# A change to a kernel

A Trainium2 kernel in raw Bass. Each change is traced through the code before it is run; then its result is given, and at the end why.

## The inputs

From the reference program:

~~~python
D_MODEL = 1024
BATCH = 1
SEQ = 256
DEPTH = 1
MIX_WIDTH = 512
N_BRANCH = 4
MLA_HEADS = 8
QK_NOPE = 64
QK_ROPE = 32
V_HEAD = 64
Q_LORA = 384
KV_LORA = 256
ROPE_THETA = 10000.0
Q_BLOCK = 128
POOL_WINDOWS = (2, 4, 8, 16)
POOL_GROUP = MIX_WIDTH // 4
SSD_HEADS = 8
SSD_HEADDIM = 64
SSD_GROUPS = 2
SSD_STATE = 64
SSD_CHUNK = 128
CONV_WIDTH = 4
SSD_XBC = SSD_HEADS * SSD_HEADDIM + 2 * SSD_GROUPS * SSD_STATE
LRU_BLOCKS = 8
LRU_BLOCK = MIX_WIDTH // LRU_BLOCKS
LRU_C = 8.0
D_FF = 4 * D_MODEL
PLE_DIM = 256
EPS = 1e-6
SPLIT_SIZES = (Q_LORA, KV_LORA, QK_ROPE,
               MIX_WIDTH,
               MIX_WIDTH, SSD_XBC, SSD_HEADS,
               MIX_WIDTH, MIX_WIDTH,
               N_BRANCH * D_MODEL)
IN_COLS = sum(SPLIT_SIZES)
DEPTH_2 = 2
HEAD_DIM = 64
N_HEADS = D_MODEL // HEAD_DIM
ATTN_WIDTH = N_HEADS * HEAD_DIM
ATTN_SCALE = HEAD_DIM ** -0.5
N_MIXERS = 4
ROW_CHUNK = 128
REL_BUCKETS = 32
REL_MAX_DIST = 2048
SB_CLIP = 60.0
NSA_KV_HEADS = 4
def setup_inputs(seed=0):
    out = dict(first_inputs(seed))
    for name, value in second_inputs(seed + 1).items():
        if name != "x":
            out[name + "_2"] = value
    return out
def setup_inputs(seed=0):
    import zlib
    import numpy as np
    out = dict(_drawn_inputs(seed))
    spreads = {}
    factors = {'q_norm': 8.0,
     'kv_norm': 2.879,
     'lru_b_a': 60.42,
     'lru_b_i': 30.833,
     'g_ple': 4.548,
     'rel_table_2': 6.982,
     'ln2_g_2': 8.77,
     'ln2_b_2': 11.67,
     'ssd_conv_b': 4.332}
    for name, (base, spread) in spreads.items():
        noise = np.random.default_rng([zlib.crc32(name.encode()), seed]).standard_normal(out[name].shape)
        drawn = base * np.exp(spread * noise) if base else spread * noise
        out[name] = jnp.asarray(drawn.astype(out[name].dtype))
    for name, factor in factors.items():
        out[name] = (out[name] * factor).astype(out[name].dtype)
    return out
~~~

## The kernel

This version passes the check below. Parts that the changes do not touch are left out, as marked.

~~~python
from contextlib import ExitStack
import numpy as np
import concourse.bass as bass
from concourse import mybir
F32 = mybir.dt.float32
BF16 = mybir.dt.bfloat16
F16 = mybir.dt.float16
I32 = mybir.dt.int32
ALU = mybir.AluOpType
ACT = mybir.ActivationFunctionType
AX = mybir.AxisListType
P = 128
S = 256
T = S // P
D = 1024
KD = D // P
MIX = 512
KM = MIX // P
# ... lines 19 to 27 left out
NE = 16
DE = 256
H2 = 16
# ... lines 31 to 36 left out
W_POW, A_POW = 2.0 ** 8, 2.0 ** 3
SUM_POW = W_POW * A_POW
# ... lines 39 to 43 left out
FF0, DIL0, DOUT0, MOE0, SBI0, SBO0, MOE1 = 24, 43, 61, 63, 87, 93, 95
# ... lines 45 to 70 left out
EXPERT_AT = {x: i for i, x in enumerate(EXPERT_HALVES)}
# ... lines 72 to 139 left out
def build(nc, a, out):
    ctx = ExitStack()
    with ctx:
        sems = {}
        def sig(name):
            if name not in sems:
                sems[name] = ctx.enter_context(nc.semaphore(name))
            return sems[name]
# ... lines 148 to 164 left out
        ps = ctx.enter_context(nc.psum_tensor("ps", [P, 8, 512], F32))
# ... lines 166 to 253 left out
        act16 = hilo(actw)
        sbq16 = hilo(arena[:, 2048:4096])
# ... lines 256 to 271 left out
        q2T = u_q2.rearrange("p (g c s) -> p g c s", g=3, c=KD)
        k2T = take(3 * KD * S).rearrange("p (g c s) -> p g c s", g=3, c=KD)
        v2 = take(3 * T * D).rearrange("p (g t n) -> p g t n", g=3, t=T)
# ... lines 275 to 295 left out
        sb_z, sb_l = sb_sets[0::2], sb_sets[1::2]
        at[0] = 0
        aT_hi, aT_lo = (half(take(KD * S // 2)).rearrange("p (k s) -> p k s", k=KD) for _ in range(2))
# ... lines 299 to 341 left out
        def _(sp):
            def place(h):
                kn, c = HSHAPE[h]
                return w_ring[:, h % RING, 0:kn * c].rearrange("p (k n) -> p k n", k=kn)
# ... lines 346 to 348 left out
            def halves(n, w, c0):
                k0 = 0
                for h in (2 * n, 2 * n + 1):
                    kn, c = HSHAPE[h]
                    place_free(h)
                    sp.dma_start(place(h), w[:, k0:k0 + kn, c0:c0 + c]).then_inc(sig(f"w_landed{h % RING}"), 16)
                    k0 += kn
# ... lines 356 to 401 left out
            sp.dma_start(ln_gb[:, 0, :], bcast(a["g_final"], D)).then_inc(sig("ld_gb"), 16)
# ... lines 403 to 408 left out
            for i in range(8):
                halves(32 + i, a["w_ff2"][0, 512 * i:512 * i + 512, :].rearrange("(k p) n -> p k n", p=P), 0)
# ... lines 411 to 413 left out
            spread = bass.AP(tensor=rel_dram.tensor, offset=1, ap=[[1, P], [384, H2], [1, S]])
            sp.dma_start(rel_spread, spread).then_inc(sig("ld_spread"), 16)
            halves(40, a["w_ple"].rearrange("o (k p) n -> (o p) k n", p=P), 0)
            w = a["w_ple_gate"].rearrange("o (k p) n -> (o p) k n", p=P)
            halves(41, w, 0)
            halves(42, w, 512)
            w = a["dil_w_in_2"].rearrange("o (k p) n -> (o p) k n", p=P)
            def dil_group(g):
                for s in range(6):
# ... lines 423 to 429 stand in the diff
            def gb(m):
                layer, name = m // 2, ("ln1", "ln2")[m % 2]
                sp.wait_ge(sig("x_full"), m + 1)
                if m == 0:
                    sp.wait_ge(sig("dil_pv"), KD)
                sp.dma_start(ln_gb[:, 0, :], bcast(a[name + "_g_2"], D, layer * D)).then_inc(sig("ld_gb"), 16)
                sp.dma_start(ln_gb[:, 1, :], bcast(a[name + "_b_2"], D, layer * D)).then_inc(sig("ld_gb"), 16)
            def experts(layer, n0, gains=None):
# ... lines 438 to 479 left out
            halves(DOUT0, w, 0)
            halves(DOUT0 + 1, w, 512)
            experts(0, MOE0, 0)
# ... lines 483 to 489 stand in the diff
            halves(SBO0 + 1, w, 512)
            experts(1, MOE1)
            gb(3)
# ... lines 493 to 498 left out
        def _(pool):
# ... lines 500 to 533 left out
            for h in range(H2):
                if h == 2:
                    pool.wait_ge(sig("w_lo"), 2 * DOUT0 + 3)
# ... lines 537 to 540 left out
            for m in range(4):
                rsqrt_tiles(6 + m)
                if m < 3:
                    pool.wait_ge(sig("ld_gb"), 16 + 32 * (m + 1))
                    pool.wait_ge(sig(("w_lo", "qkv_out", "w_lo")[m]), (2 * MOE0 + 8, 22, 2 * MOE1 + 8)[m])
# ... lines 546 to 550 left out
        def _(pe):
            def weights(h, later=0):
                pe.wait_ge(sig("w_lo"), h + 1 + later)
                return operands(h)
# ... lines 555 to 560 left out
            def idle_turns(n, bank):
                for _ in range(n):
                    pe.matmul(ps[:, bank, :], zero16[:, 0:P], zero16[:, :], start=True, stop=True)
# ... lines 564 to 571 left out
            def turn_tile(i, t):
                pe.wait_ge(sig(f"xn{t}_ready"), i + 1)
                for k in range(KD):
                    ins = pe.transpose(ps[:, TURN_BANKS[i][t] + k // 4, (k % 4) * P:(k % 4 + 1) * P],
                                       x_norm[:, t, k * P:(k + 1) * P], ident)
                    if k % 2:
                        ins.then_inc(sig("xp_pe"), 1)
            def tile_ready(i):
                return lambda t, b: pe.wait_ge(sig("xp_dve"), 4 * i + 2 * t + b + 1)
            def gemm_tok(n, bank, cols, turn=None, mid=None):
                for b in range(2):
                    if turn is not None:
                        pe.wait_ge(sig("xp_dve"), 4 * turn + 2 + 2 * b)
                    w_h, w_l = weights(2 * n + b)
                    for t in range(T):
                        hi, lo = slice(t * P, (t + 1) * P), slice(S + t * P, S + (t + 1) * P)
                        for k in range(4):
                            kk = 4 * b + k
# ... lines 590 to 595 left out
            def gemm_tiles(n, banks, ready, aT=act16, later=0, mid=None):
                for t in range(T):
                    hi, lo = slice(t * P, (t + 1) * P), slice(S + t * P, S + (t + 1) * P)
                    for s in range(2):
                        for b in range(2):
# ... lines 601 to 603 left out
                            w_h, w_l = operands(h) if t else weights(h, later)
                            for k in range(4):
                                kk = 4 * b + k
# ... lines 607 to 611 left out
                            elif s and b:
                                ins.then_inc(sig("first_tile"), 1)
                            if mid and (t, s, b) in mid:
                                mid[t, s, b]()
            def gemm_T(n, bank, chunks, between=None):
                for b in range(2):
                    w_h, w_l = weights(2 * n + b)
                    for c in range(chunks):
                        o, cols = (c % 2) * S, slice(c * P, (c + 1) * P)
                        for k in range(4):
                            kk = 4 * b + k
                            for i, (v, u) in enumerate(((w_h, 0), (w_h, S), (w_l, 0))):
                                ins = pe.matmul(ps[:, bank + c // 2, o:o + S], v[:, k, cols], act16[:, kk, u:u + S],
                                                start=(kk + i + c % 2 == 0), stop=(kk == KD - 1 and i == 2),
                                                skip_group_check=True)
# ... lines 627 to 644 left out
            for k in range(5):
                src, kk = (cq, k) if k < 3 else (ckv, k - 3)
# ... lines 647 to 667 left out
            for b, k0, kn in ((0, 0, 2), (1, 2, 1)):
                w_h, w_l = weights(10 + b)
                for t in range(T):
                    hi, lo = slice(t * P, (t + 1) * P), slice(S + t * P, S + (t + 1) * P)
                    for h in range(2):
                        c = slice(h * 384, (h + 1) * 384)
                        for k in range(kn):
                            for i, (u, v) in enumerate(((hi, w_h), (hi, w_l), (lo, w_h))):
                                ins = pe.matmul(ps[:, 4 + 2 * t + h, 0:384], cT[:, k0 + k, u], v[:, k, c],
                                                start=(k0 + k + i == 0), stop=(k0 + k == 2 and i == 2),
                                                skip_group_check=True)
# ... lines 679 to 689 left out
            for b in range(2):
                w_h, w_l = weights(14 + b)
# ... lines 692 to 811 left out
            def branch(i, yT, b, t):
                w_h, w_l = weights(2 * (18 + i) + b)
                hi, lo = slice(t * P, (t + 1) * P), slice(S + t * P, S + (t + 1) * P)
                for k in range(2):
                    kk = 2 * b + k
# ... lines 817 to 846 left out
            def split_T(n, aT, bank, ready, later=0):
                for b in range(2):
                    ready(b)
                    w_h, w_l = weights(2 * n + b, later)
                    for c in range(4):
                        for k in range(4):
                            kk = 4 * b + k
                            cols = slice(c * P, (c + 1) * P)
                            pe.matmul(ps[:, bank + c, :], w_h[:, k, cols], aT[:, kk, :], start=(kk == 0), stop=False,
                                      skip_group_check=True)
                            ins = pe.matmul(ps[:, bank + c, 0:S], w_l[:, k, cols], aT[:, kk, 0:S], start=False,
                                            stop=(kk == KD - 1), skip_group_check=True)
                    ins.then_inc(sig("w_used"), 1)
# ... lines 860 to 869 left out
            def ff2(i, b, t, made=False):
                w_h, w_l = (operands if made else weights)(2 * (FF0 + 8 + i) + b)
                for k in range(2):
                    kk = KM * i + 2 * b + k
# ... lines 874 to 880 left out
            for i in range(6):
# ... lines 882 to 885 left out
                if i == 0:
                    pe.wait_ge(sig("ff1_out"), 8)
                    pe.wait_ge(sig("ld_rel"), 48)
                    pe.matmul(ps[0:H2, 5, 0:384], rel_tab, onehot, start=True, stop=True).then_inc(sig("rel_pe"), 1)
# ... lines 890 to 895 left out
            ins.then_inc(sig("first_tile"), 1)
            for i in (6, 7):
                for b in range(2):
                    ff2(i, b, 1, True).then_inc(sig("w_used"), 1)
                if i == 6:
                    pe.wait_ge(sig("pT"), 1)
                    pe.wait_ge(sig("rel_row"), 1)
                    turn_tile(3, 0)
            for t in range(T):
                if t:
                    pe.wait_ge(sig("x_res"), 2)
                for b in range(2):
                    w_h, w_l = operands(80 + b) if t else weights(80 + b)
                    hi, lo = slice(t * P, (t + 1) * P), slice(S + t * P, S + (t + 1) * P)
                    for i, (u, v) in enumerate(((hi, w_h), (hi, w_l), (lo, w_h))):
                        for h in range(2):
                            ins = pe.matmul(ps[:, 2 * t + h, :], pT[:, b, u], v[:, 0, h * 512:(h + 1) * 512],
                                            start=(b + i == 0), stop=(b == 1 and i == 2), skip_group_check=True)
# ... lines 914 to 920 stand in the diff
                    ready(t, b)
# ... lines 922 to 932 stand in the diff
                for j, g in ((0, 2), (1, 1), (0, 0), (1, 2), (0, 1), (1, 0)):
                    r, o = slice(64 * j, 64 * j + 64), 768 * j + S * g
                    if (j, g) == (1, 0):
                        pe.wait_ge(sig("dil_shared"), m + 1)
                    ins = pe.matmul(ps[:, 2 + o // 512, o % 512:o % 512 + S], q2T[r, g, m, P:S], k2T[r, g, m, :],
                                    start=True, stop=True)
                    if (j, g) == (0, 2):
                        ins.then_inc(sig("dil_shared"), 1)
                ins.then_inc(sig("dil_late"), 1)
            def dil_early(m):
                if m:
                    pe.wait_ge(sig("dil_max"), 3 * m)
                for g in range(3):
                    for j in range(2):
                        r = slice(64 * j, 64 * j + 64)
                        ins = pe.matmul(ps[:, j, g * P:(g + 1) * P], q2T[r, g, m, 0:P], k2T[r, g, m, 0:P],
                                        start=True, stop=True)
                ins.then_inc(sig("dil_early"), 1)
            def dil_turn(m, i):
                j, r = i // 3, i % 3
                pe.wait_ge(sig("dil_exp"), 4 * m + 1 + j + (2 if r == 0 else 0))
# ... lines 954 to 963 left out
            def dil_spread(m):
# ... lines 965 to 969 left out
                for t in range(T):
                    for j, r, _ in heads(m):
                        c = 8 * (m % 2) + 4 + (2 if t == 0 else 0) + j
                        ins = pe.matmul(ps[r, 7, S + t * P:S + (t + 1) * P], den[:, c:c + 1].broadcast_to([P, 64]), ident,
                                        start=(t == 0), stop=(t == 1), skip_group_check=True)
                ins.then_inc(sig("dil_r"), 1)
            def dil_pv(m):
# ... lines 977 to 981 left out
                for g in range(3):
                    for kt in range(2):
                        for j, r, c in heads(m):
                            o = g * S + kt * P
                            pe.matmul(ps[r, 7, P:S], v2[:, g, kt, c], dil_e1[m % 3][j][:, o:o + P],
                                      start=(g + kt == 0), stop=(g + kt == 3), skip_group_check=True)
                    for j, r, c in heads(m):
# ... lines 989 to 1000 stand in the diff
            def dil_o_ready(t, b):
                pe.wait_ge(sig("dil_lo"), KD // 2 * (b + 1))
            gemm_tiles(DOUT0, (0, 2), dil_o_ready, mid={(1, 0, 1): lambda: turn_tile(5, 0)})
            def experts(layer, n0, turn):
                def router(t):
                    for k in range(KD):
                        ins = pe.matmul(ps[:, 5, t * NE:(t + 1) * NE], rowsT[:, k, t * P:(t + 1) * P], router_w[:, k, :],
                                        start=(k == 0), stop=(k == KD - 1))
                    return ins
                def products(bank, u_h, u_l, kk, c, w_h, w_l, k):
                    for m, (u, v) in enumerate(((u_h, w_h), (u_h, w_l), (u_l, w_h))):
                        ins = pe.matmul(ps[:, bank, :], u[:, kk, c], v[:, k, :],
                                        start=(kk + m == 0), stop=(kk == KD - 1 and m == 2))
                    return ins
                def gate_up(j, b, t, made=False, part=(0, 1)):
                    for i in part:
                        h = 2 * n0 + EXPERT_AT["up", j, b, i]
                        w_h, w_l = operands(h) if made else weights(h)
# ... lines 1019 to 1022 left out
                def gate_up_few(j, b):
                    c = block_of(j)
                    for i in range(2):
                        w_h, w_l = weights(2 * n0 + EXPERT_AT["up", j, b, i])
# ... lines 1027 to 1047 left out
                def down_few(b, j):
# ... lines 1049 to 1051 left out
                    w_h, w_l = weights(2 * n0 + EXPERT_AT["down", j, b])
                    for f in range(2):
                        c = slice(f * P, (f + 1) * P)
                        for m, (u, v) in enumerate(((hT_hi, w_h), (hT_hi, w_l), (hT_lo, w_h))):
                            for h in range(2):
                                ins = pe.matmul(ps[:, 6 + h, :], u[:, b, c], v[:, f, h * 512:(h + 1) * 512],
                                                start=(b + f + m == 0), stop=(b == 1 and f == 1 and m == 2),
                                                skip_group_check=True)
# ... lines 1060 to 1067 left out
                def down(b, j, tiles=(0, 1)):
                    last = b == 1 and j == NE // 2 - 1
                    pe.wait_ge(sig("moe_hT"), NE * layer + 1 + b + j * 2)
                    w_h, w_l = weights(2 * n0 + EXPERT_AT["down", j, b])
                    for t in tiles:
                        for f in range(2):
                            c = slice(f * S + t * P, f * S + (t + 1) * P)
                            for u, v in ((hT_hi, w_h), (hT_hi, w_l), (hT_lo, w_h)):
                                for h in range(2):
                                    ins = pe.matmul(ps[:, 2 * t + h, :], u[:, b, c], v[:, f, h * 512:(h + 1) * 512],
                                                    start=False, stop=(last and f == 1 and u is hT_lo),
                                                    skip_group_check=True)
                    if last and t == 0:
                        ins.then_inc(sig("first_tile"), 1)
# ... lines 1082 to 1173 left out
                pe.wait_ge(sig("aT_lo"), 4 * layer + 1)
                gate_up(0, 0, 0)
                turn_tile(turn, 1)
# ... lines 1177 to 1186 left out
                pe.wait_ge(sig("aT_lo"), 4 * layer + 2)
                for j in range(NE // 2):
                    pair(j)
# ... lines 1190 to 1197 stand in the diff
                for j in range(2):
                    r, b = slice(64 * j, 64 * j + 64), 2 * (m % 2) + j
                    pe.matmul(ps[:, b, 0:S], k2T[r, 0, m, 0:P], q2T[r, 0, m, :], start=True, stop=True)
                    ins = pe.matmul(ps[:, b, S:384], k2T[r, 0, m, P:S], q2T[r, 0, m, P:S], start=True, stop=True)
                ins.then_inc(sig("sb_z"), 1)
            def sb_r(m):
# ... lines 1204 to 1206 left out
                for j in range(2):
                    pe.matmul(ps[:, 4 + j, 0:384], low, sb_l[m][:, j, :], start=True, stop=False,
                              skip_group_check=True)
                    ins = pe.matmul(ps[:, 4 + j, P:S], ones, sb_l[m][:, j, S:384], start=False, stop=True,
                                    skip_group_check=True)
                ins.then_inc(sig("sb_r"), 1)
            def sb_pv(m):
# ... lines 1214 to 1216 left out
                for kt, q, s in ((0, slice(0, S), slice(0, S)), (1, slice(P, S), slice(S, 384))):
                    for j in range(2):
                        c = 64 * (2 * m + j)
# ... lines 1220 to 1230 stand in the diff
            gemm_tiles(SBO0, (0, 2), sb_o_ready, mid={(1, 0, 1): lambda: turn_tile(7, 0)})
            experts(1, MOE1, 7)
        def turned_tile(eng, copy, i, t, half, done, norm):
            eng.wait_ge(sig("xp_pe"), KD * i + 4 * t + 2 * half + 2)
            for k in range(4):
                c = NPROW + 16 * norm + 4 * half + k
                ins = copy((actT if i == 6 else rowsT)[:, 4 * half + k, t * P:(t + 1) * P],
# ... lines 1238 to 1241 left out
        def _(act):
            def copy(dst, src, scale=1.0, bias=None):
                if bias is not None:
                    return act.activation(dst, src, ACT.Identity, scale=scale, bias=bias)
                return act.activation(dst, src, ACT.Copy, scale=scale)
            def hi(h, used=0, turns=0):
                kn, c = HSHAPE[h]
                act.wait_ge(sig(f"w_landed{h % RING}"), LANDED[h] + turns)
                if hi_free(h) > 0:
                    act.wait_ge(sig("w_used"), hi_free(h) + used)
                copy(hi16(h)[:, 0:kn * c], w_ring[:, h % RING, 0:kn * c], W_POW).then_inc(sig("w_hi"), 1)
# ... lines 1253 to 1264 left out
            def tile_high(i, t, gains):
                for b in range(2):
                    src = ps[:, TURN_BANKS[i][t] + b, :].rearrange("p (k s) -> p k s", k=4)
                    dst = act16[:, 4 * b:4 * b + 4, t * P:(t + 1) * P]
                    act.wait_ge(sig("xp_pe"), KD * i + 4 * t + 2 * b + 2)
# ... lines 1270 to 1278 left out
            copy(x_norm[:, 1, :], x_norm[:, 1, :], rstd[:, 1:2]).then_inc(sig("xn1_ready"), 1)
# ... lines 1280 to 1290 left out
            copy(cq, bank_pair(0, 384), 1.0 / SUM_POW).then_inc(sig("out_by_act"), 1)
# ... lines 1292 to 1294 left out
            copy(up, bank_pair(2, 512), 1.0 / SUM_POW).then_inc(sig("out_by_act"), 1)
# ... lines 1296 to 1303 left out
            act.activation(z_silu, bank_pair(3, 512), ACT.Silu, scale=1.0 / SUM_POW).then_inc(sig("out_by_act"), 1)
# ... lines 1305 to 1325 left out
            act.activation(lru_g, ps[:, 0:2, :].rearrange("p b (c s) -> p (b c) s", c=2), ACT.Gelu_apprx_tanh,
                           scale=1.0 / SUM_POW).then_inc(sig("out_by_act"), 1)
            act.wait_ge(sig("qT_pe"), 1)
            copy(qT[0:QKD, :, :], ps[0:QKD, 4:8, :].rearrange("p b (h s) -> p (b h) s", h=2)).then_inc(sig("qT"), 1)
# ... lines 1330 to 1339 left out
            copy(kT[0:QKD, :, :], ps[0:QKD, 4:8, :].rearrange("p b (h s) -> p (b h) s", h=2)).then_inc(sig("kT"), 1)
# ... lines 1341 to 1352 left out
            def xs_out():
                act.wait_ge(sig("xs_pe"), 1)
                copy(xs_tok, ps[:, 6:8, :]).then_inc(sig("xs_tok"), 1)
# ... lines 1356 to 1423 left out
            def banks(s):
                v = ps[:, 4 * (s % 2):4 * (s % 2) + 4, :]
                return v[:, :, 0:S], v[:, :, S:2 * S]
# ... lines 1427 to 1448 left out
            copy(bias_h, rel_spread[:, :, ::-1]).then_inc(sig("bias_h"), 1)
            tile_high(3, 1, "g_ple")
            def ple_gate(dst, src):
                act.activation(dst, src, ACT.Sigmoid, scale=1.0 / SUM_POW).then_inc(sig("ple_gate"), 1)
            act.wait_ge(sig("first_tile"), 3)
# ... lines 1454 to 1460 left out
            ple_gate(x_norm[:, 1, 512:], ps[:, 7, :])
            hi(88)
            hi(89)
# ... lines 1464 to 1482 stand in the diff
                act.activation(e, e, ACT.Exp, bias=mx8[:, 4 * (m % 2) + c:4 * (m % 2) + c + 1],
                               accum_out=den[:, 8 * (m % 2) + c:8 * (m % 2) + c + 1]).then_inc(sig("dil_exp"), 1)
            def dil_back(m, i):
                act.wait_ge(sig("dil_turn"), 6 * m + i + 1)
                j, r = i // 3, i % 3
                e = dil_e0[m % 3][j] if r == 0 else dil_e1[m % 3][j][:, 384 * (r - 1):384 * r]
                copy(e, ps[:, 5 + i % 2, 0:384]).then_inc(sig("dil_eT_act"), 1)
            def dil_spread(m):
                act.wait_ge(sig("dil_r"), m + 1)
                if m:
                    act.wait_ge(sig("dil_lo"), m)
                copy(dil_o, ps[:, 7, S:2 * S]).then_inc(sig("dil_rc"), 1)
# ... lines 1495 to 1501 stand in the diff
                if i == 3:
                    hi(2 * MOE0 - 1)
            def experts(layer, n0, turn):
                def split(r, j=0):
                    if 6 * j + r < 3 * NE:
                        hi(2 * n0 + 6 * j + r)
                def next_split(h, j):
                    if j < NE // 2 - 1:
                        split(h, j)
                    elif layer == 0 and h < 8:
                        hi(2 * SBI0 + h - 6)
                def tile_rounded(t):
                    turned_tile(act, copy, turn, t, 0, "xp_act", 2 * layer)
                    act.wait_ge(sig("xp_dve"), 4 * turn + 2 * t + 2)
                    act.drain()
                    copy(aT_hi[:, :, t * P:(t + 1) * P], rowsT[:, :, t * P:(t + 1) * P], A_POW).then_inc(sig("aT_hi"), 1)
# ... lines 1518 to 1525 left out
                def silu(b, j):
                    act.wait_ge(sig("w_used"), 2 * n0 + EXPERT_AT["up", j, b, 1] + 1)
# ... lines 1528 to 1533 left out
                def h_high(b, j):
                    act.wait_ge(sig("moe_hT_pe"), NE * layer + 1 + b + j * 2)
                    n, bank = S if by_slots(j) else 2 * S, 4 + (b if few(j) else 2 * b)
                    copy(hT_hi[:, b, 0:n], ps[:, bank, 0:n]).then_inc(sig("moe_hT_hi"), 1)
                def y_high(j):
                    act.wait_ge(sig("w_used"), 2 * n0 + EXPERT_AT["down", j, 1] + 1)
                    copy(y_hi, ps[:, 6:8, :].rearrange("p b n -> p (b n)"), A_POW / SUM_POW).then_inc(sig("moe_y_hi"), 1)
                def gathered(q):
# ... lines 1542 to 1549 left out
                    copy(xg_hi[:, k, c], y_rows[q % 2], A_POW).then_inc(sig("route_act"), 1)
# ... lines 1551 to 1583 left out
            experts(0, MOE0, 5)
            for t in range(T):
                turned_tile(act, copy, 6, t, 0, "xp_act", 1)
                act.wait_ge(sig("xp_dve"), 4 * 6 + 2 * t + 2)
                act.drain()
                copy(sbq16[:, :, t * P:(t + 1) * P], actT[:, :, t * P:(t + 1) * P], A_POW).then_inc(sig("aT_hi"), 1)
                if t == 0:
# ... lines 1591 to 1597 stand in the diff
            def sb_high(m):
                act.wait_ge(sig("sb_pv"), m + 1)
                copy(act16[:, m, 0:S], ps[:, 6 + m % 2, 0:S], A_POW).then_inc(sig("sb_hi"), 1)
            for g in range(H2 // 4 + 2):
                new, old = (2 * g, 2 * g + 1) if g < H2 // 4 else (), (2 * g - 4, 2 * g - 3) if g >= 2 else ()
# ... lines 1603 to 1606 left out
                    sb_exp(m)
                    if m:
                        sb_high(m - 1)
                if new:
# ... lines 1611 to 1616 stand in the diff
            experts(1, MOE1, 7)
        @block.vector
        def _(dve):
            def scaled(dst, src, scale, bias=None):
                if bias is not None:
                    return dve.tensor_scalar(dst, src, scale, bias, ALU.mult, ALU.add)
                return dve.tensor_scalar(dst, src, scale, None, ALU.mult)
            def lo(h, more=0):
                kn, c = HSHAPE[h]
                dve.wait_ge(sig("w_hi"), h + 1 + more)
                dve.scalar_tensor_tensor(out=lo16(h)[:, 0:kn * c], in0=w_ring[:, h % RING, 0:kn * c], scalar=W_POW,
                                         in1=hi16(h)[:, 0:kn * c], op0=ALU.mult, op1=ALU.subtract)\
                    .then_inc(sig("w_lo"), 1)
            def remainder(dst, k, bank, gain):
                return dve.scalar_tensor_tensor(out=dst[:, k, S:2 * S], in0=ps[:, bank, (k % 2) * S:(k % 2) * S + S],
# ... lines 1632 to 1657 left out
            def banks(s):
                v = ps[:, 4 * (s % 2):4 * (s % 2) + 4, :]
                return v[:, :, 0:S], v[:, :, S:2 * S]
# ... lines 1661 to 1687 left out
            mean_square(x_norm, D, 0, junk).then_inc(sig("ms_ready"), 1)
            dve.wait_ge(sig("rstd_ready"), 1)
            scaled(x_norm[:, 0, :], x_norm[:, 0, :], rstd[:, 0:1]).then_inc(sig("xn0_ready"), 1)
# ... lines 1691 to 1762 left out
            def conv_in(dst, first_bank, done=None):
                dve.wait_ge(sig("w_used"), done)
                scaled(dst[:, 0:2, :], ps[:, first_bank, :].rearrange("p (c s) -> p c s", c=2), 1.0 / SUM_POW)
                scaled(dst[:, 2, :], ps[:, first_bank + 1, 0:S], 1.0 / SUM_POW).then_inc(sig("out_by_dve"), 1)
# ... lines 1767 to 2004 left out
            dve.wait_ge(sig("first_tile"), 1)
# ... lines 2006 to 2027 left out
            for i in range(13):
# ... lines 2029 to 2037 left out
                if i == 9:
                    dve.wait_ge(sig("rel_pe"), 1)
                    dve.tensor_copy(rel_row, ps[0:H2, 5, 0:384]).then_inc(sig("rel_row"), 1)
# ... lines 2041 to 2060 left out
            dve.wait_ge(sig("first_tile"), 2)
# ... lines 2062 to 2081 left out
            for _ in range(2):
                dve.engine_nop().then_inc(sig("qkv_out"), 1)
            dve.wait_ge(sig("ple_gate"), 1)
            embedded(0, slice(0, D), ms[:, 0:1])
# ... lines 2086 to 2093 left out
            embedded(1, slice(512, D), ms_part[:, 1, 1:2])
            halves_sum(1)
            rms_sum(1)
            lo(88)
            scale_tile(5, 1)
            lo(89)
# ... lines 2100 to 2127 stand in the diff
                if t:
                    late = ps[:, 2:5, :].rearrange("p b n -> p (b n)")[:, 768 * j:768 * j + 768]
                    dve.tensor_tensor_reduce(dil_e1[m % 3][j].rearrange("p (g s) -> p g s", g=3),
                                             late.rearrange("p (g s) -> p g s", g=3), bm[h % 3], 1.0, -3e38, ALU.add,
# ... lines 2132 to 2140 left out
            def dil_max_late(m, j):
                dve.wait_ge(sig("dil_late"), m + 1)
                dil_negated(dil_sum(m, 1, j), 1)
            def dil_max_early(m):
                dve.wait_ge(sig("dil_early"), m + 1)
                c = dil_sum(m, 0, 0)
                dil_sum(m, 0, 1)
                dil_negated(c, 2)
            def dil_back(m, i):
                dve.wait_ge(sig("dil_turn"), 6 * m + i + 1)
                j, r = i // 3, i % 3
                e = dil_e0[m % 3][j] if r == 0 else dil_e1[m % 3][j][:, 384 * (r - 1):384 * r]
                dve.tensor_copy(e, ps[:, 5 + i % 2, 0:384]).then_inc(sig("dil_eT_dve"), 1)
            def dil_den(m):
                dve.wait_ge(sig("dil_exp"), 4 * m + 4)
# ... lines 2156 to 2159 left out
                dve.wait_ge(sig("dil_pv"), m + 1)
                dve.tensor_tensor(dil_o, ps[:, 7, 0:S], dil_o, ALU.mult).then_inc(sig("dil_o"), 1)
            def dil_low(m):
# ... lines 2163 to 2170 stand in the diff
                if i == 4:
                    lo(2 * MOE0 - 1)
            def last_tile(t):
# ... lines 2174 to 2182 left out
            def norm_add(t, c, src):
                dve.scalar_tensor_tensor(out=x_tok[:, t, c], in0=x_tok[:, t, c], scalar=ALPHA * SUM_POW, in1=src,
# ... lines 2185 to 2210 left out
            def experts(layer, n0, turn):
                m, slot = 2 * layer, (DOUT0, SBO0)[layer]
                def tile_turned(t):
                    turned_tile(dve, scaled, turn, t, 1, "xp_dve", m)
                def tile_rest(t):
                    c = slice(t * P, (t + 1) * P)
                    dve.wait_ge(sig("aT_hi"), 4 * layer + t + 1)
                    dve.scalar_tensor_tensor(out=aT_lo[:, :, c], in0=rowsT[:, :, c], scalar=A_POW, in1=aT_hi[:, :, c],
                                             op0=ALU.mult, op1=ALU.subtract).then_inc(sig("aT_lo"), 1)
# ... lines 2220 to 2226 stand in the diff
                norm_add(1, slice(0, 512), ps[:, 2, :])
                norm_part(1, 0)
                tile_turned(0)
# ... lines 2230 to 2233 left out
                norm_add(1, slice(512, D), ps[:, 3, :])
# ... lines 2235 to 2237 left out
                split(n0, 2)
                tile_turned(1)
                split(n0, 3)
# ... lines 2241 to 2343 left out
                def h_low(b, j):
                    dve.wait_ge(sig("moe_hT_hi"), NE * layer + 1 + b + j * 2)
                    n, bank = S if by_slots(j) else 2 * S, 4 + (b if few(j) else 2 * b)
# ... lines 2347 to 2395 left out
            def split(n0, r, j=0):
                if 6 * j + r < 3 * NE:
                    lo(2 * n0 + 6 * j + r)
            experts(0, MOE0, 5)
            def sbq_tile(t):
                turned_tile(dve, scaled, 6, t, 1, "xp_dve", 1)
            def sbq_rest(t):
                dve.wait_ge(sig("aT_hi"), 3 + t)
                dve.scalar_tensor_tensor(out=sbq16[:, :, S + t * P:S + (t + 1) * P], in0=actT[:, :, t * P:(t + 1) * P],
# ... lines 2405 to 2411 stand in the diff
            dve.wait_ge(sig("w_used"), 2 * (MOE0 + 24))
            norm_add(1, slice(0, D), ps[:, 2:4, :].rearrange("p b n -> p (b n)"))
            dve.wait_ge(sig("xp_act"), 4 * 6 + 2)
# ... lines 2415 to 2418 left out
            lo(2 * SBI0 + 2)
            scale_tile(7, 1, bn_mv[:, 1, 0:1])
            lo(2 * SBI0 + 3)
            sbq_tile(1)
            dve.wait_ge(sig("xp_act"), 4 * 6 + 4)
# ... lines 2424 to 2430 stand in the diff
                dve.scalar_tensor_tensor(out=sb_z[m], in0=ps[:, b:b + 2, 0:384], scalar=-SB_CLIP, in1=sb_top,
                                         op0=ALU.max, op1=ALU.min)
            def sb_ln_in(m):
                dve.drain()
                dve.tensor_scalar(sb_l[m], sb_z[m], LN_TOP, None, ALU.min).then_inc(sig("sb_zc"), 1)
# ... lines 2436 to 2439 left out
                dve.wait_ge(sig("sb_r"), m + 1)
                dve.tensor_tensor(sb_z[m], sb_z[m], ps[:, 4:6, 0:384], ALU.subtract).then_inc(sig("sb_d"), 1)
            def sb_low(m):
# ... lines 2443 to 2449 stand in the diff
            experts(1, MOE1, 7)
# ... lines 2451 to 2457 stand in the diff
                last_tile(t)
_SHAPES_IN = ("x", "p", "positions", "w_in", "w_uq", "w_ukv", "w_pool", "g_final",
              "lru_w_a", "lru_w_i", "w_branch", "w_out", "w_ff1", "w_ff2", "w_ple_gate", "w_ple",
# ... lines 2461 to 2483 left out
~~~

## The check

Each version is built for the chip and then run in the instruction-level simulator with its race detector on. The run must end, and the outputs must be finite and agree with the reference within bounds. A version can fail by a data race, a semaphore race, a deadlock, NaN or inf, wrong values, a read of memory that it has not written, or a refusal by the build. The simulator fills memory that was never written with NaN and refuses most reads of bytes that still belong to an earlier tile. The race detector takes semaphore waits and drains, with what follows from them, as order. Queue order serves between TensorE's matmuls and transposes, except in the row-tile case below; on another engine it does not order a compute instruction's write after an earlier compute instruction's read, whatever the distance. It also counts as data races, when nothing orders them, two engines on one PSUM bank and 32-partition quadrant, reads included; two matmuls from different row tiles of one tiling mode into one bank and quadrant; and two Pool instructions in which different Q7 cores both read or both write the same 16 partitions, the cores being counted from each operand's start partition. A wait on an engine's compute instruction covers its earlier compute instructions. Most reads of SBUF or PSUM bytes last written under another tensor's name are refused, padding included.

## Change 1, to the kernel above

~~~diff
--- before.py
+++ after.py
@@ -423,7 +423,7 @@
                     for i in range(2):
                         h = 2 * (DIL0 + s) + i
                         place_free(h, g * 12)
-                        sp.dma_start(place(h), w[:, 4 * i:4 * i + 4, bass.ds(g * 3 * D + 512 * ((s + 4) % 6), 512)])\
+                        sp.dma_start(place(h), w[:, 4 * i:4 * i + 4, bass.ds(g * 3 * D + 512 * (s if g == 2 else (s + 4) % 6), 512)])\
                             .then_inc(sig(f"w_landed{h % RING}"), 16)
             for g in range(3):
                 dil_group(g)
@@ -483,7 +483,7 @@
             gb(1)
             w = a["sb_w_in_2"].rearrange("o (k p) n -> (o p) k n", p=P)
             for s in range(6):
-                halves(SBI0 + s, w, 512 * ((s + 4) % 6))
+                halves(SBI0 + s, w, 512 * (4, 5, 0, 2, 1, 3)[s])
             gb(2)
             w = a["sb_w_out_2"].rearrange("o (k p) n -> (o p) k n", p=P)
             halves(SBO0, w, 0)
@@ -914,7 +914,7 @@
                     if t:
                         ins.then_inc(sig("w_used"), 1)
             gemm_tiles(41, (4, 6), tile_ready(3), mid={(0, 0, 1): lambda: turn_tile(3, 1), (1, 1, 0): lambda: turn_tile(4, 0)})
-            def qkv(n0, g, base, aT, ready, mid=None):
+            def qkv(n0, g, base, aT, ready, mid=None, last_mid=None):
                 def free(t, b):
                     if b == 0:
                         pe.wait_ge(sig("qkv_out"), base + 1 + t + g * 6)
@@ -922,11 +922,12 @@
                 gemm_tiles(n0, (0, 4), free, aT, g * 12, mid)
                 for s in range(2, 6):
                     pe.wait_ge(sig("qkv_out"), base + 1 + s + g * 6)
-                    split_T(n0 + s, aT, (s % 2) * 4, lambda b: None, g * 12)
+                    split_T(n0 + s, aT, (s % 2) * 4, last_mid if last_mid and s == 5 else lambda b: None, g * 12)
             qkv(DIL0, 0, 0, act16, tile_ready(4), {(0, 1, 0): lambda: turn_tile(4, 1)})
-            with pe.Fori(1, 3) as g:
-                qkv(DIL0, g, 0, act16, lambda t, b: None)
-            pe.wait_ge(sig("qkv_out"), 20)
+            qkv(DIL0, 1, 0, act16, lambda t, b: None)
+            for s in range(4):
+                pe.wait_ge(sig("qkv_out"), 13 + s)
+                split_T(DIL0 + s, act16, (s % 2) * 4, lambda b: None, 24)
             def dil_late(m):
                 if m:
                     pe.wait_ge(sig("dil_max"), 3 * m - 1)
@@ -989,12 +990,30 @@
                         ins = pe.matmul(ps[r, 7, 0:P], v2[:, g, 0, c], dil_e0[m % 3][j][:, g * P:(g + 1) * P],
                                         start=False, stop=(g == 2), skip_group_check=True)
                 ins.then_inc(sig("dil_pv"), 1)
-            for i in range(KD + 2):
-                if i < 2:
-                    idle_turns(8, 7)
+            def last_values(s, bank, b):
+                w_h, w_l = weights(2 * (DIL0 + 4 + s) + b, 24)
+                for t in range(T):
+                    hi, lo = slice(t * P, (t + 1) * P), slice(S + t * P, S + (t + 1) * P)
+                    for k in range(4):
+                        kk = 4 * b + k
+                        for i, (u, v) in enumerate(((hi, w_h), (hi, w_l), (lo, w_h))):
+                            ins = pe.matmul(ps[:, bank + t, :], act16[:, kk, u], v[:, k, :], start=(kk + i == 0),
+                                            stop=(kk == KD - 1 and i == 2), skip_group_check=True)
+                ins.then_inc(sig("w_used"), 1)
+            pe.wait_ge(sig("qkv_out"), 17)
+            last_values(0, 0, 0)
+            pe.wait_ge(sig("qkv_out"), 18)
+            dil_late(0)
+            last_values(0, 0, 1)
+            last_values(1, 5, 0)
+            pe.wait_ge(sig("qkv_out"), 19)
+            dil_early(0)
+            last_values(1, 5, 1)
+            for i in range(1, KD + 2):
                 staged(i, (dil_late, 0))
-                if i < 2:
+                if i == 1:
                     idle_turns(6, 7)
+                    pe.wait_ge(sig("qkv_out"), 20)
                 staged(i, (lambda m: dil_turn(m, 5), 2), (lambda m: dil_turn(m, 0), 1), (dil_early, 0),
                        (lambda m: dil_turn(m, 1), 1), (lambda m: dil_turn(m, 2), 1), (dil_spread, 1), (dil_pv, 2),
                        (lambda m: dil_turn(m, 3), 1), (lambda m: dil_turn(m, 4), 1))
@@ -1190,8 +1209,6 @@
             experts(0, MOE0, 5)
             turn_tile(6, 0)
             idle_turns(8, 4)
-            qkv(SBI0, 0, 18, sbq16, lambda t, b: pe.wait_ge(sig("aT_lo"), 3 + t), {(0, 0, 1): lambda: turn_tile(6, 1)})
-            pe.wait_ge(sig("qkv_out"), 25)
             def sb_scores(m):
                 if m >= 2:
                     pe.wait_ge(sig("sb_zc"), m - 1)
@@ -1220,11 +1237,18 @@
                         ins = pe.matmul(ps[64 * j:64 * j + 64, 6 + m % 2, q], v2[:, 0, kt, c:c + 64],
                                         sb_z[m][:, j, s], start=(kt == 0), stop=(kt == 1), skip_group_check=True)
                 ins.then_inc(sig("sb_pv"), 1)
-            sb_scores(0)
-            pe.wait_ge(sig("qkv_out"), 26)
-            for i in range(H2 // 2 + 6):
+            def first_scores(b):
+                if b:
+                    pe.wait_ge(sig("qkv_out"), 25)
+                    sb_scores(0)
+                    sb_scores(1)
+            qkv(SBI0, 0, 18, sbq16, lambda t, b: pe.wait_ge(sig("aT_lo"), 3 + t), {(0, 0, 1): lambda: turn_tile(6, 1)},
+                first_scores)
+            for i in range(1, H2 // 2 + 6):
+                if i == 3:
+                    pe.wait_ge(sig("qkv_out"), 26)
                 if 1 <= i < 4:
-                    idle_turns((8, 12, 8)[i - 1], 7)
+                    idle_turns((2, 4, 2)[i - 1], 3)
                 staged(i, (sb_pv, 6), (sb_scores, -1), (sb_r, 3))
             def sb_o_ready(t, b):
                 pe.wait_ge(sig("sb_lo"), KD // 2 * (b + 1))
@@ -1464,19 +1488,24 @@
             tile_high(4, 1, "g_final")
             act.wait_ge(sig("x_full"), 1)
             hi(90)
+            def qk_out(n0, s, g, keys, part):
+                act.wait_ge(sig("w_used"), 2 * (n0 + s + 1) + g * 12)
+                d = (q2T, k2T)[keys][:, bass.ds(g, 1), 4 * part:4 * part + 4, :]
+                copy(d.rearrange("p o c s -> p (o c) s"), banks(s)[1], (1.0 if keys else 0.125) / SUM_POW)\
+                    .then_inc(sig("qkv_low"), 1)
             def qkv(n0, g, last, unsplit):
                 for s in range(6):
                     if s >= 2:
-                        act.wait_ge(sig("w_used"), 2 * (n0 + s + 1) + g * 12)
-                        d = (q2T, k2T)[s // 2 - 1][:, bass.ds(g, 1), 4 * (s % 2):4 * (s % 2) + 4, :]
-                        copy(d.rearrange("p o c s -> p (o c) s"), banks(s)[1], (0.125 if s < 4 else 1.0) / SUM_POW)\
-                            .then_inc(sig("qkv_low"), 1)
+                        qk_out(n0, s, g, s // 2 - 1, s % 2)
                     for h in (2 * (n0 + s) + 5, 2 * (n0 + s) + 6):
                         if not last or h + 12 * g < unsplit:
                             hi(h, g * 12, g * 32)
             with act.Fori(0, 2) as g:
                 qkv(DIL0, g, False, 0)
-            qkv(DIL0, 2, True, 2 * MOE0 - 1)
+            for s in range(4):
+                qk_out(DIL0, s, 2, s // 2, s % 2)
+                hi(2 * (DIL0 + s) + 5, 24, 64)
+                hi(2 * (DIL0 + s) + 6, 24, 64)
             def dil_exp(m, t, j):
                 act.wait_ge(sig("dil_max"), 3 * m + (3 if t == 0 else 1 + j))
                 e, c = (dil_e0, dil_e1)[t][m % 3][j], (2 if t == 0 else 0) + j
@@ -1495,7 +1524,14 @@
             def dil_high(m):
                 act.wait_ge(sig("dil_o"), m + 1)
                 copy(act16[:, m, 0:S], dil_o, A_POW).then_inc(sig("dil_hi"), 1)
-            for i in range(KD + 2):
+            dil_exp(0, 1, 0)
+            dil_exp(0, 1, 1)
+            hi(2 * DOUT0 + 1)
+            hi(2 * DOUT0 + 2)
+            dil_exp(0, 0, 0)
+            dil_exp(0, 0, 1)
+            dil_back(0, 0)
+            for i in range(1, KD + 2):
                 staged(i, (dil_spread, 2), (lambda m: dil_exp(m, 1, 0), 0), (lambda m: dil_back(m, 2), 1),
                        (lambda m: dil_exp(m, 1, 1), 0), (lambda m: dil_exp(m, 0, 0), 0), (lambda m: dil_exp(m, 0, 1), 0),
                        (dil_high, 2), (lambda m: dil_back(m, 5), 1), (lambda m: dil_back(m, 0), 0))
@@ -1591,7 +1627,12 @@
                     hi(2 * SBI0 + 2)
                     hi(2 * SBI0 + 3)
             hi(2 * SBI0 + 4)
-            qkv(SBI0, 0, True, 2 * MOE1 - 1)
+            for s in range(5):
+                if s >= 2:
+                    qk_out(SBI0, s, 0, s % 2, s // 2 - 1)
+                for h in (2 * (SBI0 + s) + 5, 2 * (SBI0 + s) + 6):
+                    if h < 2 * MOE1 - 1:
+                        hi(h)
             def sb_exp(m):
                 act.wait_ge(sig("sb_d"), m + 1)
                 act.activation(sb_z[m], sb_z[m], ACT.Exp).then_inc(sig("sb_exp"), 1)
@@ -1611,6 +1652,8 @@
                     act.drain()
                 for m in new:
                     act.activation(sb_l[m], sb_l[m], ACT.Ln, bias=1.0).then_inc(sig("sb_ln"), 1)
+                if g == 0:
+                    qk_out(SBI0, 5, 0, 1, 1)
                 if g == 2:
                     hi(2 * MOE1 - 1)
             sb_high(H2 // 2 - 1)
@@ -2100,28 +2143,35 @@
             tile_low(4, 1, "g_final")
             dve.wait_ge(sig("x_full"), 1)
             lo(90)
-            def qkv(n0, g, last, unsplit):
-                for s in range(6):
-                    if s < 2:
-                        if s == 0:
-                            dve.wait_ge(sig("first_tile"), (4 if n0 == DIL0 else 9) + g)
-                        else:
-                            dve.wait_ge(sig("w_used"), 2 * (n0 + 2) + g * 12)
-                        d = v2[:, bass.ds(g, 1), s, :].rearrange("p o n -> p (o n)")
-                        ins = scaled(d, ps[:, 4 * s:4 * s + 2, :].rearrange("p b n -> p (b n)"), 1.0 / SUM_POW)
+            def qk_out(n0, s, g, keys, part, n):
+                d = (q2T, k2T)[keys][:, bass.ds(g, 1), 4 * part:4 * part + 4, :].rearrange("p o c s -> p (o c) s")
+                dve.wait_ge(sig("qkv_low"), n)
+                dve.scalar_tensor_tensor(out=d, in0=banks(s)[0], scalar=(1.0 if keys else 0.125) / SUM_POW,
+                                         in1=d, op0=ALU.mult, op1=ALU.add).then_inc(sig("qkv_out"), 1)
+            def values_out(n0, g):
+                for t in range(T):
+                    if t == 0:
+                        dve.wait_ge(sig("first_tile"), (4 if n0 == DIL0 else 8) + g)
                     else:
-                        d = (q2T, k2T)[s // 2 - 1][:, bass.ds(g, 1), 4 * (s % 2):4 * (s % 2) + 4, :]
-                        d = d.rearrange("p o c s -> p (o c) s")
-                        dve.wait_ge(sig("qkv_low"), (0 if n0 == DIL0 else 12) + s - 1 + g * 4)
-                        ins = dve.scalar_tensor_tensor(out=d, in0=banks(s)[0], scalar=(0.125 if s < 4 else 1.0) / SUM_POW,
-                                                       in1=d, op0=ALU.mult, op1=ALU.add)
-                    ins.then_inc(sig("qkv_out"), 1)
+                        dve.wait_ge(sig("w_used"), 2 * (n0 + 2) + g * 12)
+                    d = v2[:, bass.ds(g, 1), t, :].rearrange("p o n -> p (o n)")
+                    scaled(d, ps[:, 4 * t:4 * t + 2, :].rearrange("p b n -> p (b n)"), 1.0 / SUM_POW)\
+                        .then_inc(sig("qkv_out"), 1)
+                    for h in (2 * (n0 + t) + 5, 2 * (n0 + t) + 6):
+                        lo(h, g * 12)
+            def qkv(n0, g):
+                values_out(n0, g)
+                for s in range(2, 6):
+                    qk_out(n0, s, g, s // 2 - 1, s % 2, s - 1 + g * 4)
                     for h in (2 * (n0 + s) + 5, 2 * (n0 + s) + 6):
-                        if not last or h + 12 * g < unsplit:
-                            lo(h, g * 12)
+                        lo(h, g * 12)
             with dve.Fori(0, 2) as g:
-                qkv(DIL0, g, False, 0)
-            qkv(DIL0, 2, True, 2 * MOE0 - 1)
+                qkv(DIL0, g)
+            for s in range(4):
+                qk_out(DIL0, s, 2, s // 2, s % 2, 9 + s)
+                lo(2 * (DIL0 + s) + 5, 24)
+                if s < 3:
+                    lo(2 * (DIL0 + s) + 6, 24)
             def dil_sum(m, t, j):
                 h, c = 2 * m + j, 4 * (m % 2) + (2 if t == 0 else 0) + j
                 dve.wait_ge(sig("bm"), h + 1)
@@ -2163,8 +2213,20 @@
                 dve.wait_ge(sig("dil_hi"), m + 1)
                 dve.scalar_tensor_tensor(out=act16[:, m, S:2 * S], in0=dil_o, scalar=A_POW, in1=act16[:, m, 0:S],
                                          op0=ALU.mult, op1=ALU.subtract).then_inc(sig("dil_lo"), 1)
+            def last_values_out(s):
+                dve.wait_ge(sig("w_used"), 2 * (DIL0 + 5 + s) + 24)
+                scaled(v2[:, 2, :, 512 * s:512 * s + 512], ps[:, (0, 5)[s]:(2, 7)[s], :], 1.0 / SUM_POW)\
+                    .then_inc(sig("qkv_out"), 1)
             dve.wait_ge(sig("x_full"), 1)
-            for i in range(KD + 2):
+            dil_max_late(0, 0)
+            dil_max_late(0, 1)
+            lo(2 * DOUT0)
+            last_values_out(0)
+            lo(2 * DOUT0 + 1)
+            dil_max_early(0)
+            lo(2 * DOUT0 + 2)
+            last_values_out(1)
+            for i in range(1, KD + 2):
                 staged(i, (lambda m: dil_max_late(m, 0), 0), (dil_den, 1), (lambda m: dil_max_late(m, 1), 0),
                        (lambda m: dil_back(m, 1), 1), (dil_max_early, 0),
                        (dil_scaled, 2), (lambda m: dil_back(m, 3), 1), (lambda m: dil_back(m, 4), 1), (dil_low, 2))
@@ -2220,7 +2282,7 @@
                 split(n0, 0)
                 split(n0, 1)
                 dve.wait_ge(sig("x_full"), m + 1)
-                dve.wait_ge(sig("first_tile"), (7, 10)[layer])
+                dve.wait_ge(sig("first_tile"), (6, 9)[layer])
                 norm_tile(0, ps[:, 0:2, :])
                 scale_tile(6 + m, 0, bn_mv[:, 0, 0:1])
                 dve.wait_ge(sig("w_used"), 2 * slot + 2)
@@ -2405,7 +2467,7 @@
                                          scalar=A_POW, in1=sbq16[:, :, t * P:(t + 1) * P], op0=ALU.mult, op1=ALU.subtract)\
                     .then_inc(sig("aT_lo"), 1)
             dve.wait_ge(sig("x_full"), 2)
-            dve.wait_ge(sig("first_tile"), 8)
+            dve.wait_ge(sig("first_tile"), 7)
             norm_tile(0, ps[:, 0:2, :])
             scale_tile(7, 0, bn_mv[:, 0, 0:1])
             sbq_tile(0)
@@ -2424,7 +2486,12 @@
             dve.drain()
             sbq_rest(1)
             lo(2 * SBI0 + 4)
-            qkv(SBI0, 0, True, 2 * MOE1 - 1)
+            values_out(SBI0, 0)
+            for s in range(2, 5):
+                qk_out(SBI0, s, 0, s % 2, s // 2 - 1, 12 + s - 1)
+                for h in (2 * (SBI0 + s) + 5, 2 * (SBI0 + s) + 6):
+                    if h < 2 * MOE1 - 1:
+                        lo(h)
             def sb_clip(m):
                 dve.wait_ge(sig("sb_z"), m + 1)
                 b = 2 * (m % 2)
@@ -2443,7 +2510,11 @@
                 dve.wait_ge(sig("sb_hi"), m + 1)
                 dve.scalar_tensor_tensor(out=act16[:, m, S:2 * S], in0=ps[:, 6 + m % 2, 0:S], scalar=A_POW,
                                          in1=act16[:, m, 0:S], op0=ALU.mult, op1=ALU.subtract).then_inc(sig("sb_lo"), 1)
-            for i in range(H2 // 2 + 7):
+            for m in range(2):
+                sb_clip(m)
+                sb_ln_in(m)
+            qk_out(SBI0, 5, 0, 1, 1, 16)
+            for i in range(2, H2 // 2 + 7):
                 staged(i, (sb_clip, 0), (sb_sp, 3), (sb_rest, 4), (sb_ln_in, 0), (sb_low, 7))
                 if i == 8:
                     lo(2 * MOE1 - 1)
@@ -2451,7 +2522,7 @@
             dve.wait_ge(sig("x_full"), 4)
             for t in range(T):
                 if t == 0:
-                    dve.wait_ge(sig("first_tile"), 11)
+                    dve.wait_ge(sig("first_tile"), 10)
                 else:
                     dve.wait_ge(sig("w_used"), 2 * (MOE1 + 24))
                 norm_tile(t, ps[:, 2 * t:2 * t + 2, :])
~~~

### Trace

1. The diff, hunk by hunk.
- SP: column order of `dil_w_in_2` for g == 2 becomes natural; `sb_w_in_2` slots take column blocks (4, 5, 0, 2, 1, 3).
- PE `qkv`: new `last_mid`, passed to `split_T` at s == 5. Group 1 becomes a plain call; group 2 becomes four `split_T` calls, w_lo offset 24.
- PE: `last_values` in banks 0-1 and 5-6, with `dil_late(0)` (banks 2-4) and `dil_early(0)` (banks 0-1) between; the loop starts at 1.
- PE second layer: `first_scores` issues `sb_scores(0)` and `(1)` inside slot 5; the `qkv_out` 26 wait moves to i == 3; `idle_turns` moves from bank 7 to bank 3.
- ACT: `qk_out` split out, group 2 unrolled, dilated preamble, slot 5 copied out at g == 0.
- DVE: `qk_out`, `values_out`, `last_values_out`, preambles, loops starting at 1 or 2, `first_tile` waits renumbered.

2. Do the weight columns match their destinations? In group 2, s = 0..3 give columns 0, 512, 1024, 1536: q, q, k, k. `qk_out(DIL0, s, 2, s // 2, s % 2)` agrees, and s = 4, 5 are the value columns used by `last_values`. For the second layer, s = 2..5 are q0, k0, q1, k1; `qk_out(SBI0, s, 0, s % 2, s // 2 - 1)` gives (0,0), (1,0), (0,1), and the final call gives (1,1). All agree.

3. Does the `qkv_out` count hold? Two nops give 2, groups 0 and 1 bring 14. Group 2 waits 13, 14, 15, 16 for s = 0..3: 13 is group 1's s = 4 (banks 0-3), 15 is group 2's s = 0 in the same banks. After s = 3 the count is 18, after the values 20. The second layer then counts 21 to 26, so base 18, the wait for 25 (s = 4 out) and Pool's 22 keep their meaning. For `qkv_low`, DVE waits 9..12 in group 2 and 13..16 in the second layer, matching ACT's increments.

4. Does `first_tile` lose one? Group 2 no longer runs `gemm_tiles`, so one increment goes. The printed waits change 7→6, 8→7, 9→8, 10→9, 11→10. Each later one falls by one; groups 0 and 1 keep 4 and 5. This closes for the printed waits.

5. Are weights split exactly once? 2 * DIL0 = 86. ACT covers 115..122 in group 2, then `hi(2 * DOUT0 + 1)` = 123 and 124, then 125 at i == 3. DVE covers 115..121, then 122, 123, 124, and 125 at i == 4. In the second layer s = 0..4 covers 179..188, and 189 comes later; the old s = 5 added nothing below 189. No gap.

6. Can the dilated preamble deadlock? `last_values(0, 0, 0)` needs w_lo 119, `(0, 0, 1)` 120, `(1, 5, 0)` 121, `(1, 5, 1)` 122: halves 118..121, all split by DVE before its preamble. `dil_late(0)` follows `qkv_out` 18. DVE's `dil_max_late(0, *)` needs `bm` 1 and 2; Pool holds at h == 2 for w_lo 125, which `lo(124)` supplies without needing a third `bm`. ACT's `hi(123)` follows `dil_max` 2. `dil_early(0)` needs 19, and DVE reaches `last_values_out(0)` after w_used 120, which PE gives without ACT. No cycle appears in the printed waits; `hi_free` and `place_free` are left out.

7. Are the dilated banks safe? `dil_late(0)` writes banks 2, 3, 4 after 18, when banks 0-7 have been read out except for the values being built in 0-1. `last_values(1, 5, *)` uses 5 and 6. `dil_early(0)` rewrites banks 0-1 after 19, which is DVE's read of them. `dil_turn` reuses banks 5 and 6, and `pe.wait_ge(sig("qkv_out"), 20)` precedes it, covering `ps[:, 5:7, :]`. `idle_turns(6, 7)` touches bank 7, read out by 18. The half-finished sums in banks 5-6 are in no other instruction's bank, so, since `first_mm` clears only its own bank as the Trainium skill's PSUM page states, they survive `dil_early`. `act16` is overwritten by `dil_high(0)` only after `dil_o`, itself behind `dil_pv(0)` on PE. Closed.

8. Are the early scores placed soundly? At s == 5, b == 1, PE waits for 25, so s = 4's banks 0-3 are read out and q0, k0 are written. `sb_scores(m)` writes `b = 2 * (m % 2) + j`: m = 0 fills banks 0 and 1, m = 1 fills banks 2 and 3, columns 0 to 384. Slot 5 accumulates in banks 4-7. The placement itself is sound.

9. What follows on PE? After `split_T` for s = 5 the loop enters at i = 1:
`idle_turns((2, 4, 2)[i - 1], 3)`, then `staged(...)`. `idle_turns` runs `pe.matmul(ps[:, bank, :], zero16[:, 0:P], zero16[:, :], start=True, stop=True)`, so two matmuls write zeros over all 512 columns and 128 partitions of bank 3. Bank 3 holds the j = 1 scores of m = 1. Has DVE taken them yet? The reader is `sb_clip(1)`: wait `sb_z` 2, then `in0=ps[:, b:b + 2, 0:384]` with b = 2, banks 2 and 3.

10. Does any PE wait order that read before the idle matmuls? Between `sb_scores(1)` and i = 1 PE runs only slot 5's b = 1 half, whose wait is w_lo 186. DVE does `lo(185)` at s = 3, since 2 * (87 + 3) + 5 = 185, before `sb_clip(0)`. A wait on it covers earlier DVE work, not the later clip. The wait for 26 comes only at i == 3. `sb_scores(2)` waits `sb_zc` 1, but stands after the idle matmuls and speaks only of m = 0. Thus nothing orders DVE's read against PE's write of bank 3.

11. Could the later trips have an order? At i = 2 the idle matmuls come before `sb_scores(3)`'s wait on `sb_zc` 2; only `sb_zc` 1 has been met, so `sb_clip(1)` is still uncovered. At i = 3, 26 covers clips 0 and 1 (`qk_out(SBI0, 5, 0, 1, 1, 16)` follows them), but `sb_scores(3)` filled bank 3 again at i = 2, and DVE's `sb_clip(3)` comes later than 26. This trip is also open. On trn2 the PSUM page says that a TensorE write against a VectorE read in one bank and quadrant is not arbitrated.

12. Could timing hide it? Half of slot 5 is 32 matmuls, probably longer than two clips, so at i = 1 the values may survive. The detector counts only waits and drains as order, so the pair stands as a race on every schedule. At i = 3 the zeros may also land before the clip and spoil the values.

13. Forecast: counts, columns and the dilated rearrangement hold in the printed lines. The fault met first is the filler matmuls on bank 3 against DVE's `sb_clip` of the odd m, unordered: a data race, ahead of any wrong values.

Verdict before the run: it fails with a data race (chance of passing: 4 in 100).

### Result

The version failed with a data race.

~~~text
PsumBankConflict: PSUM bank conflict (core 0): DVE READ(ps) and the earlier PE WRITE(ps) both use PSUM bank 3, partitions 0-31, and nothing orders them: the earlier instruction is PE instruction #5525 and engine DVE is only synchronized with PE instructions through #5491.
Prior Instruction I-7253 :  PE Matmult out=[dt.float32@ps_set+1536:[[4096, 128], [1, 512]]] in=[dt.bfloat16@zero16_set:[[512, 128], [1, 512]], dt.bfloat16@zero16_set:[[512, 128], [1, 128]]] start_tensor_calc=True stop_tensor_calc=True tile_size=(128, 128) tile_position=(0, 0) 
Current Instruction I-11693 : DVE TensorScalarPtr wait:S[sb_z]>=2 out=[dt.float32@arena_set+15936:[[24640, 128], [1, 768]]] in=[dt.float32@ps_set+1024:[[4096, 128], [512, 2], [1, 384]], -60, dt.float32@mats_set+640:[[1280, 128], [0, 2], [1, 384]]] op0=AluOpType.max reverse0=False op1=AluOpType.min reverse1=False apply_transpose=False is_tensor_scalar_addr=False is_scalar_tensor_tensor=True is_tensor_tensor_scan=False negate_second_output=False 
~~~

## Trying a fix

Steps 9 to 11 found this fault. I-7253 (PE #5525) is the `zero16` filler of `idle_turns` on bank 3. I-11693 is `sb_clip(1)`, waiting only for `sb_z` 2, which covers PE through #5491. The filler needs `sb_zc` before it, on banks already clipped.

~~~diff
--- before.py
+++ after.py
@@ -1249,5 +1249,6 @@
                     pe.wait_ge(sig("qkv_out"), 26)
                 if 1 <= i < 4:
-                    idle_turns((2, 4, 2)[i - 1], 3)
+                    pe.wait_ge(sig("sb_zc"), i)
+                    idle_turns((2, 4, 2)[i - 1], (1, 3, 1)[i - 1])
                 staged(i, (sb_pv, 6), (sb_scores, -1), (sb_r, 3))
             def sb_o_ready(t, b):
~~~

Trip i fills bank 1, 3, 1 after `sb_zc` i, which follows `sb_clip(i - 1)`, that bank's last reader. `sb_scores(i + 1)` then rewrites columns 0 to 384 and already waits for the same count, so no cycle is added. DVE's next clip waits for `sb_z` behind the fillers. The main risk is a hidden fault: early clips write arena tensors, whose placement is in left-out lines, while slot 5 still runs. Chance of passing: 84 in 100.

The patched version passed the check.

The pass confirms that the fillers, each after its `sb_zc` wait, no longer meet an unordered read, and, for the simulator, that the early clips are safe in the arena; the patched version was not run on a chip. It is a cure. It gives up an overlap: the fillers cannot run while PE waits for the clip, only after it. The try's words "DVE's next clip" hold only for the next clip of the filled bank, `sb_clip(i + 1)`: `sb_clip(i)` waits for scores issued before trip i's fillers, and it reads the other pair of banks.

## Why change 1 failed

The rule that decides the case comes from the check: two engines may not use one PSUM bank and 32-partition quadrant unless a wait or drain orders them. Before the change the fillers wrote bank 7, after `qkv_out` 26, and no scores were ever in that bank.

A chip could be harmed (not run): by the Trainium skill's PSUM page such an overlap raises `PSUM_COLLISION` with wrong reads, and if the zeros land first the scores are gone.

The trace in hindsight. The forecast was right. Steps 9 and 10 decided it, and both hold.

Step 12's timing, "probably longer than two clips", is a guess that leaves out `lo(187)` and `lo(188)`, which DVE also runs between `qkv_out` 25 and its clips. The message calls the PE write the earlier one, so in the run the zeros were in bank 3 before the clip read it. The further trips in step 11, i = 2 and i = 3, were not reached by the failing run; the patched version keeps both and puts a `sb_zc` wait before each. Step 6 rests partly on the left-out `hi_free` and `place_free`; the pass settles that doubt, and those about columns, counts and dilated banks, for the simulator, as the patch leaves those lines alone.

To carry over. When a change moves an engine's work to another PSUM bank, fillers included, list on every trip which other engines read or write that bank and quadrant, and find the wait or drain that orders each of those accesses with it.
